# A change to a kernel

A Trainium2 kernel in raw Bass. Each change is traced through the code before it is run; then its result is given, and at the end why.

## The inputs

From the reference program:

~~~python
D_MODEL = 2048
BATCH = 1
SEQ = 128
DEPTH = 1
DEC_BATCH = 1
DEC_SEQ = 512
PAST_LEN = 128
GRID_W = 64
NA_HEADS = 8
NA_HEAD_DIM = 128
NA_WIN_ROWS = 8
NA_WIN_COLS = 16
MLA_HEADS = 8
MLA_NOPE_DIM = 128
MLA_ROPE_DIM = 64
MLA_V_DIM = 128
Q_LORA = 512
KV_LORA = 512
NA_WIDTH = NA_HEADS * NA_HEAD_DIM
MLA_WIDTH = MLA_HEADS * MLA_V_DIM
MIX_WIDTH = NA_WIDTH + MLA_WIDTH
IN_COLS = 3 * NA_WIDTH + Q_LORA + KV_LORA + MLA_ROPE_DIM
D_FF = -(-8 * D_MODEL // (3 * 256)) * 256
ROPE_THETA = 10000.0
LN_EPS = 1e-5
RMS_EPS = 1e-6
ALPHA = (2.0 * DEPTH) ** 0.25
BETA = (8.0 * DEPTH) ** -0.25
Q_BLOCK = 128
NA_SCALE = NA_HEAD_DIM ** -0.5
MLA_SCALE = (MLA_NOPE_DIM + MLA_ROPE_DIM) ** -0.5
kernel_name = "hybrid_natten_mla_dit_step"
_drawn_inputs = setup_inputs
def setup_inputs(seed: int = 0) -> dict:
    key = jax.random.key(seed)
    ks = jax.random.split(key, 32)
    nrm = lambda k, shape, s: jax.random.normal(k, shape, jnp.float32) * s
    return {
        "x_prompt": nrm(ks[0], (BATCH, SEQ, D_MODEL), 1.0),
        "x_sample": nrm(ks[1], (DEC_BATCH, DEC_SEQ, D_MODEL), 1.0),
        "cache_na_k": nrm(ks[2], (DEC_BATCH, DEPTH, PAST_LEN, NA_HEADS, NA_HEAD_DIM), 1.0),
        "cache_na_v": nrm(ks[3], (DEC_BATCH, DEPTH, PAST_LEN, NA_HEADS, NA_HEAD_DIM), 1.0),
        "cache_mla_ckv": nrm(ks[4], (DEC_BATCH, DEPTH, PAST_LEN, KV_LORA), 1.0),
        "cache_mla_krope": nrm(ks[5], (DEC_BATCH, DEPTH, PAST_LEN, MLA_ROPE_DIM), 1.0),
        "c": nrm(ks[6], (DEC_BATCH, D_MODEL), 1.0),
        "c_ctx": nrm(ks[7], (D_MODEL,), 1.0),
        "w_mod": nrm(ks[8], (DEPTH, D_MODEL, 6 * D_MODEL), 0.5 * D_MODEL ** -0.5),
        "b_mod": nrm(ks[9], (DEPTH, 6 * D_MODEL), 0.02),
        "w_in": nrm(ks[10], (DEPTH, D_MODEL, IN_COLS), D_MODEL ** -0.5),
        "q_a_norm": 1.0 + nrm(ks[11], (DEPTH, Q_LORA), 0.02),
        "kv_a_norm": 1.0 + nrm(ks[12], (DEPTH, KV_LORA), 0.02),
        "w_q_b": nrm(ks[13], (DEPTH, Q_LORA, MLA_HEADS * (MLA_NOPE_DIM + MLA_ROPE_DIM)), Q_LORA ** -0.5),
        "w_kv_b": nrm(ks[14], (DEPTH, KV_LORA, MLA_HEADS * (MLA_NOPE_DIM + MLA_V_DIM)), KV_LORA ** -0.5),
        "na_rpb": nrm(ks[15], (DEPTH, NA_HEADS, 2 * NA_WIN_ROWS - 1, 2 * NA_WIN_COLS - 1), 0.1),
        "w_o": nrm(ks[16], (DEPTH, MIX_WIDTH, D_MODEL), BETA * MIX_WIDTH ** -0.5),
        "ln1_g": 1.0 + nrm(ks[17], (DEPTH, D_MODEL), 0.02),
        "ln1_b": nrm(ks[18], (DEPTH, D_MODEL), 0.02),
        "w_gu": nrm(ks[19], (DEPTH, D_MODEL, 2 * D_FF), D_MODEL ** -0.5),
        "w_down": nrm(ks[20], (DEPTH, D_FF, D_MODEL), BETA * D_FF ** -0.5),
        "ln2_g": 1.0 + nrm(ks[21], (DEPTH, D_MODEL), 0.02),
        "ln2_b": nrm(ks[22], (DEPTH, D_MODEL), 0.02),
    }
def setup_inputs(seed=0):
    import zlib
    import numpy as np
    out = dict(_drawn_inputs(seed))
    spreads = {}
    factors = {'cache_na_k': 8.0,
     'cache_na_v': 7.28,
     'cache_mla_ckv': 8.0,
     'cache_mla_krope': 8.0,
     'q_a_norm': 8.0,
     'kv_a_norm': 2.909,
     'w_q_b': 4.693,
     'na_rpb': 64.0,
     'ln1_g': 7.555,
     'ln1_b': 7.64,
     'ln2_g': 7.684,
     'ln2_b': 7.808}
    for name, (base, spread) in spreads.items():
        noise = np.random.default_rng([zlib.crc32(name.encode()), seed]).standard_normal(out[name].shape)
        drawn = base * np.exp(spread * noise) if base else spread * noise
        out[name] = __import__('jax').numpy.asarray(drawn.astype(out[name].dtype))
    for name, factor in factors.items():
        out[name] = (out[name] * factor).astype(out[name].dtype)
    return out
~~~

## The kernel

This version passes the check below. Parts that the changes do not touch are left out, as marked.

~~~python
import concourse.bass as bass
from concourse import mybir
from contextlib import ExitStack
P = 128
D = 2048
KD = D // P
LAT = 512
CTX = 128
T = LAT + CTX
TT = T // P
LT = LAT // P
HT = T // 2
# ... lines 13 to 30 left out
B_MOD = 0
B_V = B_MOD + 8 * 8
B_NA = B_V + 2 * 8
NA_PER = 4 * 5
B_KVL = B_NA + NH * NA_PER
# ... lines 36 to 51 left out
        self.engine, self.sem, self.n, self.i, self.per = engine, sem, 0, None, 0
# ... lines 53 to 62 left out
def at(i, per, c):
    return c if i is None else i * per + c
def build(nc, wstream, xT, xtok, cond, bmod, rpb, kcT, vc, ckvcT, krcT, lncol, lnrow, latg, bcol, rope, cap, ident, sel,
# ... lines 66 to 74 left out
    with ctx:
        def sb(name, shape, dt=f32, scope=ctx):
            return scope.enter_context(nc.sbuf_tensor(name, shape, dt))
        def sem(name):
            return ctx.enter_context(nc.semaphore(name))
        raw = sb("raw", [P, 4, 1024])
# ... lines 81 to 155 left out
        xstage = acc[:, :].rearrange("p (k t) -> p k t", k=KD)
# ... lines 157 to 168 left out
        A5 = 2 * TT * LORA
        kr = acc[:, A5:A5 + TT * ROPE].rearrange("p (t c) -> p t c", t=TT)
        krr = acc[:, A5 + TT * ROPE:A5 + 2 * TT * ROPE].rearrange("p (t c) -> p t c", t=TT)
        assert A5 + 2 * TT * ROPE <= A1
        sq = acc[:, A1:A1 + LORA]
        qr = acc[:, A2:A2 + TT * LORA].rearrange("p (t c) -> p t c", t=TT)
        assert A2 + TT * LORA <= TT * D
        krf = pb[0:ROPE, 0, :]
        xs = acc[:, :].rearrange("p (t c) -> p t c", t=TT)
        ps = [ctx.enter_context(nc.psum_tensor(f"ps{i}", [P, 512], f32)) for i in range(8)]
        mod_loaded = [sem(f"mod_loaded{i}") for i in range(8)]
        loaded = [sem(f"loaded{i}") for i in range(4)]
        hi_ready = sem("hi_ready")
        lo_ready = sem("lo_ready")
        used = sem("used")
# ... lines 184 to 190 stand in the diff
        cond_ready = sem("cond_ready")
        modrow_ready = sem("modrow_ready")
        modrow_out = [sem("modrow_out0"), sem("modrow_out1")]
        mod1_psum = sem("mod1_psum")
        mod1_ready = sem("mod1_ready")
        h_scaled = sem("h_scaled")
        h_hi = sem("h_hi")
        h_ready = sem("h_ready")
        na_consts_in = sem("na_consts_in")
        tb_in = sem("tb_in")
        tb_ready = sem("tb_ready")
        v_done = sem("v_done")
        v_evac = sem("v_evac")
        sv_out = sem("sv_out")
        vh_ready = sem("vh_ready")
# ... lines 206 to 208 left out
        scores_ready = sem("scores_ready")
        ctx_scores = sem("ctx_scores")
        max_ready = sem("max_ready")
        exp_ready = sem("exp_ready")
        p_ready = sem("p_ready")
        pt_ready = sem("pt_ready")
# ... lines 215 to 287 left out
                return lastl[:, n - B_LAST, :]
            return (wlo2 if n % slots(n) >= 2 else wlo)[:, n % 2, :]
        MOD_BANKS = [7, 5]
        CONSTS = 6
        YP = [D] * LT + [512]
        def tile_done(engine, done, before, t, last, blocks):
            if t < last:
                engine.wait_ge(done, before + t + 1)
            else:
                engine.wait_ge(used, blocks)
        block = ctx.enter_context(nc.Block())
        @block.sync
        def _(sp):
            for n in range(8):
                sp.dma_start(mraw[:, n, :], wstream[n]).then_inc(mod_loaded[n], 16)
            with sp.Fori(1, B_V // 8) as i:
# ... lines 304 to 311 stand in the diff
                    sp.dma_start(raw[:, s, :], wstream[i * 4 + s]).then_inc(loaded[s], 16)
            for n in range(N_BLOCKS // 4 * 4, N_BLOCKS):
                sp.wait_ge(lo_ready, n - 3)
                sp.dma_start(raw[:, n % 4, :], wstream[n]).then_inc(loaded[n % 4], 16)
        @block.gpsimd
        def _(pool):
            def rows_in(dst, n_cols, col, done):
                pool.dma_start(dst[0:4, 0:n_cols], modraw[:, col:col + n_cols]).then_inc(done, 16)
                pool.dma_start(dst[4:5, 0:n_cols], bmod[:, col:col + n_cols]).then_inc(done, 16)
            def modrow_store(c, r):
                pool.wait_ge(modrow_ready, c + 1)
                pool.dma_start(modraw[:, bass.ds(c * 512, 512)], modrow[:, r, :]).then_inc(modrow_out[r], 16)
            for lo, n, src in ((0, PAD, 0), (PAD, NH * RPB, 0), (PAD + NH * RPB, PAD, 0)):
                pool.dma_start(rpbpad[lo:lo + n], rpb[src:src + n]).then_inc(pad_in, 16)
            pool.wait_ge(pad_in, 48)
# ... lines 327 to 345 left out
            def v_of_head(a, src):
                nc.gpsimd.tensor_copy(vh[:, :, :], src[:, :, bass.ds(a * P, P)]).then_inc(vh_ready, 1)
# ... lines 348 to 360 left out
            with pool.Fori(1, NH) as i:
                modrow_store(i * 2 + 8, 0)
                pool.wait_ge(max_ready, i * 5 - 1)
# ... lines 364 to 426 left out
            pool.wait_ge(lnb_in, 32)
            for t in range(TT):
                pool.wait_ge(yg_ready, t + 1)
                nc.gpsimd.tensor_tensor(xs[:, t, 0:YP[t]], xs[:, t, 0:YP[t]], lnb[:, 0:YP[t]], ALU.add).then_inc(yp_ready, 1)
                pool.wait_ge(yp_ready, t + 1)
                if YP[t] < D:
                    pool.wait_ge(y_ready, 1)
                pool.dma_start(y[t], xs[:, t, :]).then_inc(y_out, 16)
            pool.wait_ge(sv_out, 16)
            pool.wait_ge(kst_out, 16 * NH)
            pool.wait_ge(skv_out, 32)
            pool.wait_ge(y_out, 16 * TT)
        @block.scalar
        def _(act):
            own = Chain(act, act_own)
# ... lines 442 to 448 stand in the diff
                act.wait_ge(loaded[n % 4], at(i, per // 4 * 16, 16 * ((n - B_V) // 4 + 1)))
                if i is not None or n >= B_V + 4:
                    act.wait_ge(used, at(i, per, n - 3 if n < B_QR else B_QR if n < B_QR + 2 else min(n - 1, B_LAST)))
                nc.scalar.activation(hi_of(n), raw[:, n % 4, :], ACT.Copy).then_inc(hi_ready, 1)
            act.wait_ge(consts_in, 16 * CONSTS)
            nc.scalar.activation(conds[:, 0], condf[:, :, :], ACT.Exp, scale=-1.0).then_inc(cond_exp, 1)
            def mod_split(i, n):
                act.wait_ge(mod_loaded[n % 8], at(i, 32, 16 * (n // 8 + 1)))
                if i is not None or n >= 4:
                    act.wait_ge(used, at(i, 16, n - 3))
                nc.scalar.activation(mhi[:, n % 4, :], mraw[:, n % 8, :], ACT.Copy).then_inc(hi_ready, 1)
            def mod_pair(i, p):
                for b in range(16):
                    c = 2 * p + b // 8
                    if b % 8 == 7:
                        act.wait_ge(used, at(i, 16, 8 * c + 8))
                        if i is not None or c >= 2:
                            act.wait_ge(mod1_psum, at(i, 2, c - 1))
                        nc.scalar.activation(modrow[:, b // 8, :], ps[MOD_BANKS[b // 8]][0:4, :],
                                             ACT.Copy).then_inc(modrow_ready, 1)
# ... lines 469 to 482 stand in the diff
            for b in range(16):
# ... lines 484 to 489 stand in the diff
                        tile_done(act, v_done, c * LT, t, LT, B_V + 8 * c + 8)
                        if c == 0 and t == 0:
                            act.wait_ge(h_ready, KD)
                        dst = t if t < LT else LT + 1
                        nc.scalar.activation(vall[:, dst, c * 512:(c + 1) * 512], ps[bank][:, :],
                                             ACT.Copy).then_inc(v_evac, 1)
                split(None, 0, B_V + b + 4)
            def stage(i, a, s, na, parts=(0, 1)):
                A = lambda c: at(i, 5, 5 * a + c)
                if s < 5 and 0 in parts:
                    act.wait_ge(scores_ready, A(s + 1))
                    if na and s < LT:
                        nc.scalar.activation(pb[:, s % 3, LAT:T], ps[5][:, 0:CTX], ACT.Copy,
                                             scale=NA_SCALE).then_inc(ctx_scores, 1)
                if 2 <= s < 7 and 0 in parts:
                    t = s - 2
                    act.wait_ge(pt_ready, A(t + 1))
                    if t == 0 and na:
                        act.wait_ge(vh_ready, (a + 1) if i is None else i + a + 1)
                    if t < LT:
                        nc.scalar.activation(PT[:, 0:4, t * P:(t + 1) * P],
                                             ps[6][:, :].rearrange("p (k q) -> p k q", k=4), ACT.Copy)
                        if na and t == 3:
                            nc.scalar.activation(kst[:, :], ps[5][:, 2 * P:3 * P], ACT.Copy).then_inc(kst_ready, 1)
                        last = ps[5][:, P:2 * P] if na else ps[7][:, 0:P]
                        nc.scalar.activation(PT[:, 4, t * P:(t + 1) * P], last, ACT.Copy).then_inc(pt_free, 1)
                    else:
                        nc.scalar.activation(PTc[:, :], ps[6][:, 0:P], ACT.Copy).then_inc(pt_free, 1)
                if s < 5 and 1 in parts:
                    act.wait_ge(max_ready, A(s + 1))
                    nb = mx[:, s % 3, 3:4]
                    if na and s < LT:
                        nc.scalar.activation(pb[:, s % 3, :], pb[:, s % 3, :], ACT.Exp, bias=nb, scale=1.0,
                                             accum_out=rs[:, s % 3, 2:3]).then_inc(exp_ready, 1)
                    elif s < LT:
                        bk = 4 if s % 2 == 0 else 0
                        nc.scalar.activation(pb[:, s % 3, 0:LAT], ps[bk][:, :], ACT.Exp, bias=nb, scale=MLA_SCALE,
                                             accum_out=rs[:, s % 3, 0:1])
                        nc.scalar.activation(pb[:, s % 3, LAT:T], ps[bk + 1][:, 0:CTX], ACT.Exp, bias=nb,
                                             scale=MLA_SCALE, accum_out=rs[:, s % 3, 1:2]).then_inc(exp_ready, 1)
                    else:
                        nc.scalar.activation(pb[:, s % 3, 0:CTX], ps[4][:, 0:CTX], ACT.Exp, bias=nb,
                                             scale=NA_SCALE if na else MLA_SCALE,
                                             accum_out=rs[:, s % 3, 2:3]).then_inc(exp_ready, 1)
                if s == 7 and 1 in parts:
                    act.wait_ge(pv_ready, (a + 1) if i is None else i + a + 1)
                    if not na:
                        act.wait_ge(o_out, 16 * a)
                    bk = 4 if na else 6
                    nc.scalar.activation(ost[:, 0:LAT], ps[bk][:, :], ACT.Copy)
                    nc.scalar.activation(ost[:, LAT:T], ps[bk + 1][:, 0:CTX], ACT.Copy).then_inc(o_evac, 1)
            def q_copy(blocks):
                act.wait_ge(used, blocks)
                nc.scalar.activation(qT[:, 0:HT], ps[0][:, 0:HT], ACT.Copy)
                nc.scalar.activation(qT[:, HT:T], ps[1][:, 0:HT], ACT.Copy).then_inc(q_evac, 1)
            def na_iter(i, stages):
                for b in range(NA_PER):
                    g, r = divmod(b, 5)
                    if b in (9, 19):
                        act.wait_ge(used, at(i, NA_PER, B_NA + b + 1))
                        row = 0 if b == 9 else 1
                        if i is None:
                            act.wait_ge(mod1_psum, 8)
                        else:
                            act.wait_ge(modrow_out[row], i * 16)
# ... lines 555 to 563 stand in the diff
            def copy_chunk(dst, c):
                for t, bank in enumerate(TOK_BANKS):
                    tile_done(act, lat_done, c * LT, t, LT, B_KVL + 8 * c + 8)
                    if c == 0 and t == 0:
                        act.wait_ge(vh_ready, NH)
                        act.wait_ge(sv_out, 16)
                    nc.scalar.activation(dst[:, t, :], ps[bank][:, :], ACT.Copy).then_inc(lat_evac, 1)
            def norm_chunk(dst, c):
                for t in range(TT):
                    if t == 0:
                        act.wait_ge(lat_evac, c * TT + TT)
                    own.link(nc.scalar.activation(sq, dst[:, t, :], ACT.Square, accum_out=small[:, t:t + 1]))
                if c:
                    act.wait_ge(kvl_ready, 1)
                nc.scalar.activation(small[:, 8:8 + TT], small[:, 0:TT], ACT.Sqrt, scale=1.0 / LORA,
                                     bias=RMS_EPS).then_inc(lat_rt, 1)
            for b in range(17):
# ... lines 581 to 593 left out
                if B_KVL + b + 4 < B_QR:
                    split(None, 0, B_KVL + b + 4)
                if b < 8:
                    stage(None, NH - 1, b, True)
                if b == 8:
                    norm_chunk(kvl, 0)
            split(None, 0, B_QR)
            split(None, 0, B_QR + 1)
# ... lines 602 to 613 left out
            split(None, 0, B_QR + 2)
# ... lines 615 to 619 left out
            split(None, 0, B_QR + 3)
# ... lines 621 to 623 left out
            for c in range(2):
                split(None, 0, B_VM + 2 * c + 2)
# ... lines 626 to 628 left out
                split(None, 0, B_VM + 2 * c + 3)
# ... lines 630 to 636 left out
            for h in range(NH + 1):
# ... lines 638 to 644 left out
                if h:
                    stage(None, last, 5, False)
                    stage(None, last, 6, False)
                if more:
                    stage(None, cur, 0, False)
                    split(None, 0, B_HEAD + h + 2)
                    stage(None, cur, 1, False)
                if h:
                    stage(None, last, 7, False)
                if more:
                    for s in range(2, 4):
                        stage(None, cur, s, False)
                    stage(None, cur, 4, False, (1,))
                    stage(None, cur, 4, False, (0,))
# ... lines 659 to 675 left out
            for b in range(32):
# ... lines 677 to 688 left out
                else:
                    split(None, 0, B_WO + b + 2)
# ... lines 691 to 704 left out
            split(None, 0, B_FF + 1)
            def ff_group(i, g0):
                for b in range(16 if g0 == NG - 1 else FF_PER):
                    if b < 16:
# ... lines 709 to 712 left out
                        if q == 3:
                            act.wait_ge(gate_done, at(i, GT, GT * g0 + j + 1))
# ... lines 715 to 717 left out
                        split(i, FF_PER, B_FF + FF_PER * g0 + b + 2)
                        if q == 3:
                            act.wait_ge(f_ready, at(i, GT, GT * g0 + j + 1))
                            nc.scalar.activation(fh[:, j, :], tmp[:, 0, :], ACT.Copy).then_inc(f_hi, 1)
                    else:
                        split(i, FF_PER, B_FF + FF_PER * g0 + b + 2)
# ... lines 724 to 727 left out
            for n in range(B_LAST + 2, N_BLOCKS):
                split(None, 0, n)
# ... lines 730 to 732 left out
        def _(dve):
            V = nc.vector
            own = Chain(dve, dve_own)
            def split(i, per, n):
                if i is None and n >= N_BLOCKS:
                    return
                dve.wait_ge(hi_ready, at(i, per, n + 1))
                V.tensor_tensor(lo_of(n), raw[:, n % 4, :], hi_of(n).bitcast(f32),
                                ALU.subtract).then_inc(lo_ready, 1)
            dve.wait_ge(consts_in, 16 * CONSTS)
            dve.wait_ge(cond_exp, 1)
            own.link(V.tensor_scalar(conds[:, 0], conds[:, 0], 1.0, None, ALU.add))
            own.link(V.reciprocal(conds[:, 0], conds[:, 0]))
            own.link(V.tensor_tensor(conds[:, 1], conds[:, 0], condf[:, :, :], ALU.mult))
            own.link(V.tensor_copy(condw[:, :, 0:2], conds[:, 1]))
            V.tensor_tensor(condw[:, :, 2:4], conds[:, 1], condw[:, :, 0:2].bitcast(f32),
                            ALU.subtract).then_inc(cond_ready, 1)
            def mod_split(i, n):
                dve.wait_ge(hi_ready, at(i, 16, n + 1))
                V.tensor_tensor(mlo[:, n % 4, :], mraw[:, n % 8, :], mhi[:, n % 4, :].bitcast(f32),
                                ALU.subtract).then_inc(lo_ready, 1)
            for n in range(16):
                mod_split(None, n)
# ... lines 756 to 763 stand in the diff
                                         1.0, None, ALU.add))
            dve.wait_ge(mod1_psum, 8)
            psum1 = ps[6][:, 0:4 * KD].rearrange("p (k c) -> p k c", c=2)
            bc = bcols[:, :].unsqueeze(2).to_broadcast([P, 2 * KD, 2])
# ... lines 768 to 775 stand in the diff
                ins.then_inc(h_scaled, 1)
            def h_rest(k):
                dve.wait_ge(h_hi, k + 1)
                V.tensor_tensor(hl[:, k, :], xstage[:, k, :], hh[:, k, :].bitcast(f32), ALU.subtract).then_inc(h_ready, 1)
            for b in range(16):
                if b < 7:
                    ks = list(range(4) if b == 0 else range(2 * b + 2, 2 * b + 4))
                    if b == 0:
                        h_part(0)
                    for k in ks:
# ... lines 786 to 791 stand in the diff
                if s < 5 and 0 in parts:
                    r = s % 3
                    dve.wait_ge(scores_ready, A(s + 1))
                    if na and s < LT:
                        if s == 0:
                            dve.wait_ge(tb_ready, (a + 1) if i is None else i + a + 1)
                        own.link(V.scalar_tensor_tensor(out=pb[:, r, 0:LAT], in0=ps[4][:, :], scalar=NA_SCALE,
                                                        in1=TB[:, (6 - 2 * s) * GRID:(14 - 2 * s) * GRID],
                                                        op0=ALU.mult, op1=ALU.add))
                        dve.wait_ge(ctx_scores, (4 * a + s + 1) if i is None else i * 4 + 4 * a + s + 1)
                        own.link(V.reduce_max(mx[:, r, 2:3], pb[:, r, :], AX.X))
                        scale = -1.0
                    elif s < LT:
                        bk = 4 if s % 2 == 0 else 0
                        V.reduce_max(mx[:, r, 0:1], ps[bk][:, :], AX.X)
                        own.link(V.reduce_max(mx[:, r, 1:2], ps[bk + 1][:, 0:CTX], AX.X))
                        own.link(V.tensor_tensor(mx[:, r, 2:3], mx[:, r, 0:1], mx[:, r, 1:2], ALU.max))
                        scale = -MLA_SCALE
                    else:
                        own.link(V.reduce_max(mx[:, r, 2:3], ps[4][:, 0:CTX], AX.X))
                        scale = -(NA_SCALE if na else MLA_SCALE)
                    V.tensor_scalar(mx[:, r, 3:4], mx[:, r, 2:3], scale, None, ALU.mult).then_inc(max_ready, 1)
                if 1 <= s < 6 and 1 in parts:
                    t = s - 1
                    r = t % 3
                    dve.wait_ge(exp_ready, A(t + 1))
                    if not na and t < LT:
                        own.link(V.tensor_tensor(rs[:, r, 2:3], rs[:, r, 0:1], rs[:, r, 1:2], ALU.add))
                    own.link(V.reciprocal(rs[:, r, 3:4], rs[:, r, 2:3]))
                    n = T if t < LT else CTX
                    V.tensor_scalar(pb[:, r, 0:n], pb[:, r, 0:n], rs[:, r, 3:4], None, ALU.mult).then_inc(p_ready, 1)
            def k_copy(blocks, n):
                dve.wait_ge(used, blocks)
                V.tensor_copy(kT[:, 0:n], ps[2][:, 0:n])
                V.tensor_copy(kT[:, n:2 * n], ps[3][:, 0:n]).then_inc(k_evac, 1)
            def na_iter(i, stages):
                for b in range(NA_PER):
                    g, r = divmod(b, 5)
# ... lines 830 to 839 stand in the diff
                na_iter(i, True)
                own.leave(NH - 1)
            def norm_chunk(dst, c, done):
                dve.wait_ge(lat_rt, c + 1)
                own.link(V.reciprocal(small[:, 16:16 + TT], small[:, 8:8 + TT]))
                for t in range(TT):
                    V.scalar_tensor_tensor(out=dst[:, t, :], in0=dst[:, t, :], scalar=small[:, 16 + t:17 + t],
                                           in1=latgt[:, 1 - c, :], op0=ALU.mult, op1=ALU.mult).then_inc(done, 1)
            def rotate(dst, src, tmp_, t, nh):
                cos = ropet[:, 0, t, :]
                sin = ropet[:, 1, t, :]
                v = lambda x: x.rearrange("p (h q u j) -> p h q u j", h=nh, q=2, u=2)
                sn = sin.rearrange("p (q u j) -> p q u j", q=2, u=2)
                for q in range(2):
                    for u in range(2):
# ... lines 855 to 860 left out
            for b in range(17):
                if B_KVL + b + 4 < B_QR:
                    split(None, 0, B_KVL + b + 4)
                if b < 8:
                    stage(None, NH - 1, b, True)
# ... lines 866 to 868 left out
            split(None, 0, B_QR)
            split(None, 0, B_QR + 1)
# ... lines 871 to 887 left out
            split(None, 0, B_QR + 2)
            for t in range(TT):
# ... lines 890 to 896 left out
                if t in (0, 1, 3):
                    split(None, 0, B_VM + 1 + (t + 1) // 2)
            for n in range(B_VM + 4, B_VM + 6):
                split(None, 0, n)
            for h in range(NH + 1):
                if h:
                    stage(None, NH + h - 1, 5, False)
                if h < NH:
                    dve.wait_ge(used, B_HEAD + h + 1)
                    V.tensor_copy(kT[:, 0:KEYS // 2], ps[0][:, 0:KEYS // 2]).then_inc(k_evac, 1)
                    for s in range(5):
                        stage(None, NH + h, s, False)
                        if s == 1:
                            split(None, 0, B_HEAD + h + 2)
# ... lines 911 to 930 left out
            for b in range(32):
# ... lines 932 to 957 left out
                if b < 31:
                    split(None, 0, B_WO + b + 2)
# ... lines 960 to 969 left out
            split(None, 0, B_FF + 1)
            def ff_group(i, g0, last=False):
                for b in range(16 if last else FF_PER):
                    if b < 16:
# ... lines 974 to 977 left out
                        if q == 3:
                            n = at(i, GT, GT * g0 + j + 1)
# ... lines 980 to 985 left out
                            dve.wait_ge(used, at(i, FF_PER, B_FF + FF_PER * g0 + b + 1))
# ... lines 987 to 990 left out
                        split(i, FF_PER, B_FF + FF_PER * g0 + b + 2)
# ... lines 992 to 995 left out
                    else:
                        c, q = divmod(b - 16, 2)
                        if q == 1:
# ... lines 999 to 1001 left out
                            for t, bank in enumerate(DOWN_BANKS):
                                n = at(i, 4 * TT, (4 * g0 + c) * TT + t + 1)
                                if t < LT:
                                    dve.wait_ge(down_done, at(i, 4 * LT, (4 * g0 + c) * LT + t + 1))
                                else:
                                    dve.wait_ge(used, at(i, FF_PER, B_FF + FF_PER * g0 + b + 1))
# ... lines 1008 to 1011 left out
                        split(i, FF_PER, B_FF + FF_PER * g0 + b + 2)
# ... lines 1013 to 1018 left out
            for n in range(B_LAST + 2, N_BLOCKS):
                split(None, 0, n)
# ... lines 1021 to 1043 left out
        def _(pe):
# ... lines 1045 to 1049 left out
            def arrived(i, per, n):
                pe.wait_ge(lo_ready, at(i, per, n + 1))
# ... lines 1052 to 1088 left out
            def turn_rows(i, c):
                pe.wait_ge(modrow_ready, at(i, 2, c + 1))
                for j in range(4):
                    o = at(i, 16, 8 * c + 2 * j)
# ... lines 1093 to 1112 left out
            for c in range(2):
                for b in range(8):
                    n = B_V + 8 * c + b
                    arrived(None, 0, n)
                    if c == 0:
                        pe.wait_ge(h_ready, 2 * b + 2)
                        if b == 0:
                            pe.wait_ge(modrow_ready, 8)
                    tok_block(n, hh, hl, 2 * b, b == 0, b == 7, TOK_BANKS,
                              before=(lambda t: pe.wait_ge(v_evac, t + 1)) if c == 1 and b == 0 else None,
                              after=(lambda t, ins: ins.then_inc(v_done, 1)) if b == 7 else None
                              ).then_inc(used, 1)
            def stage(i, a, s, na, kcached=None, h=None, only=None):
                A = lambda c: at(i, 5, 5 * a + c)
                one = (lambda c: a + c if i is None else i + a + c)
                def scores():
                    if s < 5:
                        bk = 4 if na or s % 2 == 0 else 0
# ... lines 1131 to 1139 stand in the diff
                        q = qT[:, s * P:(s + 1) * P]
                        if s < LT:
                            if na:
                                mm(ps[bk][:, :], q, kT[:, 0:LAT], start=True, stop=True)
                                mm(ps[bk + 1][:, 0:CTX], q, kcached, start=True, stop=True).then_inc(scores_ready, 1)
                            else:
                                qq = qrT[:, h, s * P:(s + 1) * P]
                                mm(ps[bk][:, :], q, kT[:, 0:LAT], start=True, stop=False)
                                mm(ps[bk][:, :], qq, krT[:, 0:LAT], start=False, stop=True)
                                mm(ps[bk + 1][:, 0:CTX], q, kT[:, LAT:T], start=True, stop=False)
                                mm(ps[bk + 1][:, 0:CTX], qq, krT[:, LAT:T], start=False, stop=True).then_inc(scores_ready, 1)
                        elif na:
                            mm(ps[4][:, 0:CTX], q, kT[:, LAT:T], start=True, stop=True).then_inc(scores_ready, 1)
                        else:
                            mm(ps[4][:, 0:CTX], q, kT[:, T:KEYS], start=True, stop=False)
                            mm(ps[4][:, 0:CTX], qrT[:, h, LAT:T], krT[:, T:KEYS], start=False,
                               stop=True).then_inc(scores_ready, 1)
                def transposes():
                    if 2 <= s < 7:
                        t = s - 2
                        pe.wait_ge(p_ready, A(t + 1))
                        if t:
                            pe.wait_ge(pt_free, A(t))
                        elif not na:
                            pe.wait_ge(o_evac, a)
                        if t < LT:
                            for k in range(4):
                                nc.tensor.transpose(ps[6][:, k * P:(k + 1) * P], pb[:, t % 3, k * P:(k + 1) * P], idt[:, :])
                            if na and t == 3:
                                nc.tensor.transpose(ps[5][:, 2 * P:3 * P], kT[:, LAT:T], idt[:, :])
                            last = ps[5][:, P:2 * P] if na else ps[7][:, 0:P]
                            nc.tensor.transpose(last, pb[:, t % 3, LAT:T], idt[:, :]).then_inc(pt_ready, 1)
# ... lines 1172 to 1177 stand in the diff
                    transposes()
                elif only == "scores":
                    scores()
                if s == 7:
                    pe.wait_ge(pt_free, A(5))
                    pe.wait_ge(vh_ready, one(1))
                    bk = 4 if na else 6
                    for k in range(5):
                        mm(ps[bk][:, :], vh[:, k, :], PT[:, k, :], start=(k == 0), stop=(k == 4))
                    mm(ps[bk + 1][:, 0:CTX], vh[:, 5, :], PTc[:, :], start=True, stop=True).then_inc(pv_ready, 1)
            def na_iter(i, stages):
                for b in range(NA_PER):
                    g, r = divmod(b, 5)
                    n = B_NA + b
                    if r == 0:
                        arrived(i, NA_PER, n)
                        before = None
                        if b == 0:
                            if i is None:
                                before = lambda o: pe.wait_ge(v_evac, TT + 1 + o)
                            else:
                                before = lambda o: pe.wait_ge(q_evac if o < 2 else k_evac, i + 0)
                        feat_block(n, hh, hl, 4 * g, g == 0, g == 3, before=before).then_inc(used, 1)
                    else:
                        m = 4 * g + r - 1
# ... lines 1203 to 1216 stand in the diff
            for b in range(17):
                n = B_KVL + b
                arrived(None, 0, n)
                if b < 16:
                    c, q = divmod(b, 8)
                    before = None
                    if c == 0 and q == 0:
                        def before(t):
                            if t < 4:
                                pe.wait_ge(q_evac if t < 2 else k_evac, NH)
                            else:
                                pe.wait_ge(modrow_ready, MOD_CHUNKS)
                    elif q == 0:
                        before = lambda t: pe.wait_ge(lat_evac, t + 1)
                    ins = tok_block(n, hh, hl, 2 * q, q == 0, q == 7, TOK_BANKS, before=before,
# ... lines 1232 to 1248 left out
                if b < 8:
                    stage(None, NH - 1, b, True, kct[:, NH - 1, :])
# ... lines 1251 to 1280 left out
            for c in range(2):
                for q in range(2):
# ... lines 1283 to 1290 left out
                    elif not q:
# ... lines 1292 to 1298 left out
            for h in range(NH + 1):
                last, cur, more = NH + h - 1, NH + h, h < NH
                if more:
# ... lines 1302 to 1307 left out
                    else:
                        def before(o):
                            if o == 1:
                                stage(None, last, 4, False, only="turn")
# ... lines 1312 to 1316 left out
                elif h:
                    stage(None, last, 4, False, only="turn")
                if h:
                    stage(None, last, 5, False, only="turn")
                if more:
                    stage(None, cur, 0, False, h=h, only="scores")
                if h:
                    stage(None, last, 6, False, only="turn")
                if more:
                    stage(None, cur, 1, False, h=h, only="scores")
                if h:
                    stage(None, last, 7, False)
                if more:
                    for s in range(2, 5):
                        stage(None, cur, s, False, h=h, only="scores")
                        if s < 4:
                            stage(None, cur, s, False, only="turn")
# ... lines 1334 to 1378 left out
            def ff_group(i, g0):
                for b in range(16 if g0 == NG - 1 else FF_PER):
                    n = B_FF + FF_PER * g0 + b
                    arrived(i, FF_PER, n)
                    if b < 16:
                        j, q = divmod(b, 4)
                        def before(o, j=j, q=q):
# ... lines 1386 to 1392 left out
                            if j >= 2 or (j == 1 and later):
                                pe.wait_ge(gate_used if o < 2 else f_ready, at(i, GT, GT * g0 + j - 1))
                            if later and (j == 0 or (j == 1 and o == 3)):
                                pe.wait_ge(down_evac, at(i, 4 * TT, (4 * g0 - 1) * TT + DOWN_BANKS.index(UP_BANKS[j][o]) + 1))
# ... lines 1397 to 1403 left out
                    else:
                        c, q = divmod(b - 16, 2)
                        def before(t, c=c, q=q):
                            if q:
                                return
                            if c:
                                pe.wait_ge(down_evac, at(i, 4 * TT, (4 * g0 + c - 1) * TT + t + 1))
                            else:
                                pe.wait_ge(gate_used if t < 2 else f_ready, at(i, GT, GT * g0 + (3 if t < 4 else 4)))
                        pe.wait_ge(f_lo, at(i, GT, GT * g0 + 2 * q + 2))
# ... lines 1414 to 1444 left out
_NAMES = ["wstream", "xT", "xtok", "cond", "bmod", "rpb", "kcT", "vc", "ckvcT", "krcT", "lncol", "lnrow", "latg",
# ... lines 1446 to 1454 left out
def _layout(np, a):
    f = {k: np.asarray(v) for k, v in a.items()}
    w_in, w_mod, w_qb, w_kvb = f["w_in"][0], f["w_mod"][0], f["w_q_b"][0], f["w_kv_b"][0]
    na = NH * P
    mod = _tok_blocks(np, w_mod)
    v = _tok_blocks(np, w_in[:, 2 * na:3 * na])
    qk = _feat_blocks(np, w_in[:, 0:na].reshape(D, NH, P), w_in[:, na:2 * na].reshape(D, NH, P))
    lat = w_in[:, 3 * na:]
# ... lines 1463 to 1481 left out
    out = {
        "wstream": np.concatenate(parts, axis=0),
        "xT": x.reshape(T, KD, P).transpose(2, 1, 0),
# ... lines 1485 to 1534 left out
~~~

## The check

Each version is built for the chip and then run in the instruction-level simulator with its race detector on. The run must end, and the outputs must be finite and agree with the reference within bounds. A version can fail by a data race, a semaphore race, a deadlock, NaN or inf, wrong values, a read of memory that it has not written, or a refusal by the build. The simulator fills memory that was never written with NaN and refuses most reads of bytes that still belong to an earlier tile.

## Change 1, to the kernel above

~~~diff
--- before.py
+++ after.py
@@ -184,7 +184,7 @@
         act_own = sem("act_own")
         dve_own = sem("dve_own")
         consts_in = sem("consts_in")
-        x_in = sem("x_in")
+        x_in = [sem(f"x_in{i}") for i in range(8)]
         pad_in = sem("pad_in")
         tbl_in = sem("tbl_in")
         cond_exp = sem("cond_exp")
@@ -304,8 +304,10 @@
                 for s in range(8):
                     sp.wait_ge(lo_ready, i * 8 + (s - 7))
                     sp.dma_start(mraw[:, s, :], wstream[i * 8 + s]).then_inc(mod_loaded[s], 16)
-            for n in range(B_V, B_V + 4):
-                sp.dma_start(raw[:, n % 4, :], wstream[n]).then_inc(loaded[n % 4], 16)
+            for g in range(8):
+                sp.dma_start(xstage[:, 2 * g:2 * g + 2, :], xT[:, 2 * g:2 * g + 2, :]).then_inc(x_in[g], 16)
+                if g < 4:
+                    sp.dma_start(raw[:, g, :], wstream[B_V + g]).then_inc(loaded[g], 16)
             with sp.Fori(B_V // 4 + 1, N_BLOCKS // 4) as i:
                 for s in range(4):
                     sp.wait_ge(lo_ready, i * 4 + (s - 3))
@@ -442,7 +444,6 @@
             for dst, src in ((idt[:, :], ident), (selt[:, :], sel), (condf[:, :, :], cond), (lncols[:, :, :], lncol),
                              (ropet[:, :, :, :], rope), (bcols[:, :], bcol)):
                 act.dma_start(dst, src).then_inc(consts_in, 16)
-            act.dma_start(xstage, xT).then_inc(x_in, 16)
             def split(i, per, n):
                 if i is None and n >= N_BLOCKS:
                     return
@@ -469,14 +470,13 @@
                     n = 16 * p + b + 4
                     if i is not None or n < B_V:
                         mod_split(i, n)
-                    else:
-                        split(None, 0, n)
             for n in range(4):
                 mod_split(None, n)
             mod_pair(None, 0)
             with act.Fori(1, 3) as i:
                 mod_pair(i, 0)
             mod_pair(None, 3)
+            split(None, 0, B_V)
             def h_part(k):
                 act.wait_ge(h_scaled, k + 1)
                 nc.scalar.activation(hh[:, k, :], xstage[:, k, :], ACT.Copy).then_inc(h_hi, 1)
@@ -484,6 +484,8 @@
                 if b < 7:
                     for k in (range(4) if b == 0 else range(2 * b + 2, 2 * b + 4)):
                         h_part(k)
+                        if b == 0 and k:
+                            split(None, 0, B_V + k)
                 if b % 8 == 7:
                     c = b // 8
                     for t, bank in enumerate(TOK_BANKS):
@@ -555,9 +557,13 @@
                         nc.scalar.activation(modrow[:, row, :], ps[7][0:4, :], ACT.Copy).then_inc(modrow_ready, 1)
                     if b == 15:
                         q_copy(at(i, NA_PER, B_NA + b + 1))
+                    if stages and b == NA_PER - 1:
+                        stage(i, -1, 7, True)
                     split(i, NA_PER, B_NA + b + 4)
-                    if stages and r:
-                        stage(i, -1, 2 * g + (r > 2), True, ((r - 1) % 2,))
+                    if stages and r in (1, 2):
+                        stage(i, -1, 2 * g, True, (r - 1,))
+                    elif stages and r == 4 and b < NA_PER - 1:
+                        stage(i, -1, 2 * g + 1, True)
             na_iter(None, False)
             with act.Fori(1, NH) as i:
                 na_iter(i, True)
@@ -756,8 +762,7 @@
             with dve.Fori(1, 4) as i:
                 for n in range(16):
                     mod_split(i, n)
-            for n in range(B_V, B_V + 4):
-                split(None, 0, n)
+            split(None, 0, B_V)
             def mod_cols(dst, psum):
                 V.tensor_copy(dst[:, 0:KD, :], psum[:, 0:2 * KD].rearrange("p (k c) -> p k c", c=2))
                 own.link(V.tensor_scalar(dst[:, KD:2 * KD, :], psum[:, 2 * KD:4 * KD].rearrange("p (k c) -> p k c", c=2),
@@ -768,8 +773,8 @@
             V.tensor_tensor(mod1[:, 0:KD, :], psum1[:, 0:KD, :], bc[:, 0:KD, :], ALU.add)
             own.link(V.scalar_tensor_tensor(out=mod1[:, KD:2 * KD, :], in0=psum1[:, KD:2 * KD, :], scalar=1.0,
                                             in1=bc[:, KD:2 * KD, :], op0=ALU.add, op1=ALU.add))
-            dve.wait_ge(x_in, 16)
             def h_part(k):
+                dve.wait_ge(x_in[k // 2], 16)
                 for lo, hi, c in ((0, LAT, 0), (LAT, T, 1)):
                     ins = V.tensor_scalar(xstage[:, k, lo:hi], xstage[:, k, lo:hi], mod1[:, KD + k, c:c + 1],
                                           mod1[:, k, c:c + 1], ALU.mult, ALU.add)
@@ -786,6 +791,8 @@
                         if k + 1 < KD:
                             h_part(k + 1)
                         h_rest(k)
+                        if b == 0 and k:
+                            split(None, 0, B_V + k)
                 split(None, 0, B_V + b + 4)
             def stage(i, a, s, na, parts=(0, 1)):
                 A = lambda c: at(i, 5, 5 * a + c)
@@ -830,10 +837,10 @@
                     if b == 15:
                         k_copy(at(i, NA_PER, B_NA + b + 1), HT)
                     split(i, NA_PER, B_NA + b + 4)
-                    if stages and r in (1, 3):
-                        stage(i, -1, 2 * g + (r == 3), True, (0,))
-                    if stages and r in (0, 4):
-                        stage(i, -1, 2 * g + (r == 4), True, (1,))
+                    if stages and r in (1, 4):
+                        stage(i, -1, 2 * g + (r == 4), True, (0,))
+                    if stages and r in (0, 3):
+                        stage(i, -1, 2 * g + (r == 3), True, (1,))
             na_iter(None, False)
             with dve.Fori(1, NH) as i:
                 own.enter(i, 1, 14)
@@ -1131,9 +1138,7 @@
                         if s == 0:
                             pe.wait_ge(q_evac, one(1))
                             pe.wait_ge(k_evac, one(1))
-                        if na and s:
-                            pe.wait_ge(max_ready, A(s))
-                        elif not na and s != 1:
+                        if not na and s != 1:
                             pe.wait_ge(exp_ready, A(max(s - 1, 0)))
                         if s == 0 and i is None and na:
                             pe.wait_ge(o_evac, a)
@@ -1172,6 +1177,8 @@
                         else:
                             nc.tensor.transpose(ps[6][:, 0:P], pb[:, t % 3, 0:P], idt[:, :]).then_inc(pt_ready, 1)
                 if na:
+                    if 1 <= s < 6:
+                        pe.wait_ge(max_ready, A(s))
                     transposes()
                     scores()
                 elif only == "turn":
@@ -1203,14 +1210,14 @@
                         if i is None and m == 0:
                             pe.wait_ge(v_evac, 2 * TT)
                         mod_block(i, NA_PER, n, m % 8, (8 + m // 8) if i is None else i * 2 + 8 + m // 8)
-                    if stages and r in (1, 3):
-                        s = 2 * g + (r == 3)
+                    if stages and r in (1, 4):
+                        s = 2 * g + (r == 4)
                         if s == 0:
                             na_first_wait(i)
                         stage(i, -1, s, True, kct[:, i - 1, :])
             def na_first_wait(i):
                 pe.wait_ge(na_consts_in, 80)
-                pe.wait_ge(vh_ready, i)
+                pe.wait_ge(lo_ready, at(i, NA_PER, B_NA + 4))
             na_iter(None, False)
             with pe.Fori(1, NH) as i:
                 na_iter(i, True)
~~~

### Trace

1. The hunks, in order.
 - `x_in` becomes eight semaphores.
 - Sync: eight DMAs into `xstage` (two k planes each) go out between the mod ring and the weight ring, with the four `raw` loads among them.
 - Scalar: the single `xT` DMA goes away. `mod_pair` no longer splits blocks 64..67 (B_V = 64). Block 64 is split after `mod_pair(None, 3)`, and 65..67 after `h_part(1..3)`.
 - Scalar `na_iter`: stages move, and stage 7 now precedes `split(i, NA_PER, B_NA + b + 4)` at b = 19.
 - Vector: same split move, a wait on `x_in[k // 2]` per k, and NA stage parts moved to r in (1,4) and (0,3).
 - Tensor: the `max_ready` wait moves ahead of the transposes and covers s = 1..5. Stages sit at r in (1,4). `na_first_wait` waits on `lo_ready` instead of `vh_ready`. Banks 4, 5 and 6 are concerned.

2. Who fills `xstage`? DMA g writes planes 2g and 2g+1 and adds 16 to `x_in[g]`. `dve.wait_ge(x_in[k // 2], 16)` stands before the in-place scaling: k = 0 and 1 wait on g = 0, k = 15 on g = 7. Scalar reads the planes only after `h_scaled`. The Trainium skill's DMA page says only the full 16 means that all data landed, and warns against sharing a semaphore between flights; here each flight has its own. No gap remains.

3. Is the `raw` ring intact? `raw[:, g, :]` receives block 64+g on `loaded[g]`. The ring's first trip is i = 17: `lo_ready >= 65 + s` before slot s is overwritten. That count means block 64+s has been subtracted, and its `hi_ready` wait covers Scalar's read. These are the same four loads on the same semaphores as before.

4. Can the moved splits lock up? Scalar: split 64, h_part 0, h_part 1, split 65, h_part 2, split 66, h_part 3, split 67, split 68. Vector: split 64, mod columns, h_part 0, then k=0: h_part 1, rest 0; k=1: h_part 2, rest 1, split 65; k=2: h_part 3, rest 2, split 66; k=3: h_part 4, rest 3, split 67; split 68.
 - Vector's rest 1 needs `h_hi` 2, which precedes Scalar's split 65. Scalar's h_part 2 needs `h_scaled` 3, issued by Vector before rest 1.
 - Split 68 needs `used >= 65`. Tensor block 64 needs `lo_ready` 65, `h_ready` 2 and `modrow_ready` 8, all available.
 - Vector's split 64 waits for Scalar to finish `mod_pair(None, 3)`, which needs `used` 64 and `mod1_psum` up to 6, both Tensor's. Of the splits, Tensor's mod blocks need only `lo_ready` up to 64.
 Both increment orders stay 64, 65, 66, 67, so counts still name blocks. No cycle.

5. NA schedule for head i-1 in trip i.
 - Tensor stages 0..7 at b = 1, 4, 6, 9, 11, 14, 16, 19.
 - Scalar: 0 at b = 1 and 2; 1 at 4; 2 at 6 and 7; 3 at 9; 4 at 11 and 12; 5 at 14; 6 at 16 and 17; 7 at 19.
 - Vector maxima 0..4 at b = 1, 4, 6, 9, 11; normalisations t = 0..4 at b = 3, 5, 8, 10, 13.
 The b = 19 exclusion on Scalar prevents a second stage 7. Vector's links are 8 + 1 + 5 = 14, matching `own.enter(i, 1, 14)`.

6. Do those waits close? Counts below are relative to the head.
 - b = 1..3: scores 1, max 1, exp 1 (Scalar b = 2), p 1 (Vector b = 3).
 - b = 4: Tensor waits max 1, gives scores 2; Scalar copies context; Vector gives max 2; Scalar gives exp 2. Vector b = 5 gives p 2.
 - b = 6: Tensor waits max 2 and p 1, transposes t = 0, gives scores 3; Scalar frees it (pt_free 1).
 - b = 9: Tensor waits max 3 (Vector b = 6), p 2, pt_free 1. Vector b = 8 waited exp 3 from Scalar b = 7. Scalar's exp 4 needs max 4, which Vector makes at b = 9.
 - b = 11: max 4, p 3, pt_free 2. b = 14: max 5, p 4 (Vector b = 10), pt_free 3. b = 16: p 5 (Vector b = 13), pt_free 4. b = 19: pt_free 5.
 Splits at b need only Tensor's block b (`n - 3`), issued before its stage at b. No wait points to later work.

7. Does moving `max_ready` open bank 4 or 5? Scores s overwrite bank 4 and columns 0:128 of bank 5. Max s means Vector has read bank 4, and for s up to 4 its wait on `ctx_scores` covers Scalar's read of bank 5. The wait now also precedes transposes into bank 5 columns 128:384. The Trainium skill's PSUM page makes any two engines in one bank and quadrant a collision, disjoint columns included. Scalar's reads of the transposed pieces are kept apart too: its stage s first waits `scores_ready` A(s+1), so Tensor has finished the scores written after those transposes, and the next transposes need `pt_free`. At s = 5 no scores follow, and s = 6 touches bank 6 after pt_free 4.

8. Are slots reused early? `pb` slot 0 for s = 3 held t = 0, transposed at Tensor stage 2, before scores 4. `mx` and `rs` slot 0 were finished with at Vector b = 3 and by exp 1, before max 4. Across heads, slots 0 and 1 are last transposed at stages 5 and 6, before the next scores 1. `qT` is rewritten at b = 15 after `used` includes block 15, while Tensor's last read of it is at b = 11. `kT` is last read by the transpose at b = 14, still ahead of block 15 on Tensor's queue. That closes the one-block shift.

9. Question: without `vh_ready`, may stage 0 of the next head overwrite banks 4 and 5 before the output is evacuated? In the rolled loop no `o_evac` wait applies, since that wait requires `i is None`. The new wait in trip i is 20i + B_NA + 4, block 3 of that trip. It is split at b = 19 of trip i-1 as `B_NA + 23`: 20(i-1) + B_NA + 24, the same number. Scalar's stage 7 evacuates 4 and 5 immediately before that split, and the skill states that ScalarE is strict FIFO. Vector subtracts after `hi_ready`, so Tensor's wait covers the evacuation. Had the split stayed ahead of stage 7 this would fail; the hunk moved it.

10. First and last trips. At i = 1 no output exists; for any bank last used by V, Tensor already waited `v_evac` 2*TT. At i = 7 the following stage is unrolled and waits `o_evac` 7. `vh` is still guarded at stage 7 by `pe.wait_ge(vh_ready, one(1))`, and `kct` by `na_consts_in`. The wait on block 3 cannot lock: its load needs `lo_ready` through the preceding block, and its split needs `used` through block 19 of the last trip.

11. Scalar at b = 19: `used`, modrow copy, stage 7 on `pv_ready`, then split. Tensor's stage 7 follows block 19, which was split at b = 15. The modrow copy still precedes stage 7, so Pool's `modrow_store` is not delayed behind it. Pool's remaining lines are left out; the printed `max_ready >= 5i - 1` still means four maxima of head i-1. `ost` and `kst` writes keep the Scalar `vh_ready` wait at t = 0.

12. The unrolled last NA head: Tensor at b waits max b, made by Vector at b-1. The MLA condition `not na and s != 1` is the old branch unchanged.

13. Nothing found fails. The riskiest access is the next head's score write into banks 4 and 5, closed by `pe.wait_ge(lo_ready, at(i, NA_PER, B_NA + 4))` together with stage 7 ahead of the split. The remaining doubt is in left-out Pool and Tensor lines. The forecast is a pass.

Verdict before the run: it passes the check (chance of passing: 87 in 100).

### Result

The version passed the check.

## Why change 1 passed

A near version failed with a data race:

~~~text
PsumBankConflict: PSUM bank conflict (core 0): PE WRITE(ps5) and the earlier Activation READ(ps5) both use PSUM bank 5, partitions 0-31, and nothing orders them: the earlier instruction is Activation instruction #157 and engine PE is only synchronized with Activation instructions through #155.
Prior Instruction I-964 : ACT Activation wait:S[scores_ready]>=R[Activation_tmp_961] out=[dt.float32@pb_set+1152:[[1920, 128], [1, 128]]] in=[dt.float32@ps5_set:[[512, 128], [1, 128]], 0, 0.08838834764831845, 0] func=ActivationFunctionType.Copy  update:S[ctx_scores]++1
[cut]
~~~

From that version to this one:

~~~diff
--- before.py
+++ after.py
@@ -1139,7 +1139,5 @@
                             pe.wait_ge(q_evac, one(1))
                             pe.wait_ge(k_evac, one(1))
-                        if na and s:
-                            pe.wait_ge(max_ready, A(s))
-                        elif not na and s != 1:
+                        if not na and s != 1:
                             pe.wait_ge(exp_ready, A(max(s - 1, 0)))
                         if s == 0 and i is None and na:
@@ -1180,4 +1178,6 @@
                             nc.tensor.transpose(ps[6][:, 0:P], pb[:, t % 3, 0:P], idt[:, :]).then_inc(pt_ready, 1)
                 if na:
+                    if 1 <= s < 6:
+                        pe.wait_ge(max_ready, A(s))
                     transposes()
                     scores()
~~~

The easiest place to break was Tensor stage 2 of the rolled NA loop. It transposes t = 0 into `ps[5][:, P:2 * P]` while Scalar may still be copying stage 1's context scores from `ps[5][:, 0:CTX]`. Code and message together give the rule: two engines may not touch one PSUM bank and quadrant unordered, even at disjoint columns, as the skill's PSUM page also states.

In the old kernel Vector took stage 1's maximum, after waiting `ctx_scores`, before publishing `p_ready` 1. The Vector hunk now normalises t = 0 at b = 3 and takes that maximum at b = 4, so `p_ready` 1 no longer covers the copy. Stage 2 has no `pt_free` wait either (`if t:`). From stage 3 on, `pt_free` does cover it, because Scalar publishes it after the same stage's context copy.

The near version waited `max_ready` only inside `scores()`, after the transposes. Its message shows an Activation read of `ps5` writing `pb_set+1152`, which is 640 + 512: slot 1, column LAT. With s < 4 that is stage 1. The PE write is likely stage 2's `last` transpose. `pe.wait_ge(max_ready, A(s))` before `transposes()` orders the pair.

The trace in hindsight. The forecast was right. Step 7 decided it: "The wait now also precedes transposes into bank 5 columns 128:384". It did not say that only stage 2 depends on this, nor what had guarded it before.

No number in the trace proved false, but step 10 names the wrong block: by `sp.wait_ge(lo_ready, i * 4 + (s - 3))` a load needs `lo_ready` only through the block four earlier, the last one in its slot, and not through the preceding block. Its conclusion stands. Recounted: 14 links; `lo_ready` 20i + B_NA + 4 on both sides in step 9; waits max 2 and p 1 at b = 6.

Step 4's "need only `lo_ready` up to 64" and the claim that `mod1_psum` is Tensor's rest on left-out lines. So does which banks step 10's "last used by V" covers, since TOK_BANKS and the body of `mod_block` are not printed (`MOD_BANKS = [7, 5]` is).

The pass settles the doubt of step 13 over Pool and Tensor lines for the simulator only; a chip run is not run.

To carry over. When a consumer's stages are reordered across engines, check for each first trip that skips a wait (here `if t:`) whether the remaining semaphore still implies the other engine's read of the same PSUM bank. Place the replacing wait before every write to that bank, not just before the matmuls.
